# Moving the first query/key weight split into the normalisation block, with its buffers and semaphores given a longer life

A Trainium2 kernel in raw Bass, reviewed for correctness before it was run.

## The reference

~~~python
import math
import jax
import jax.numpy as jnp
from jax import lax
import numpy as np
D_MODEL = 1024
BATCH = 1
SEQ = 512
DEPTH = 1
DEC_BATCH = 8
DEC_SEQ = 4
PAST_LEN = 256
PAGE_SIZE = 128
HEAD_DIM = 64
N_HEADS_FOX = 8
N_HEADS_DIL = 8
W_FOX = N_HEADS_FOX * HEAD_DIM
W_DIL = N_HEADS_DIL * HEAD_DIM
D_MIX = W_FOX + W_DIL
N_IN = 3 * W_FOX + 3 * W_DIL + N_HEADS_FOX
DIL_CONFIGS = ((128, 1), (512, 4), (2048, 16))
MAX_WINDOW = 2048
Q_BLOCK = 128
N_BUCKETS = 32
MAX_DISTANCE = 2048
N_KEYS = 128
N_EXPERTS = N_KEYS * N_KEYS
PEER_HEADS = 8
PEER_TOPK = 16
D_QUERY = 256
PEER_BLOCK = 256
RMS_EPS = 1e-6
FORGET_BIAS_INIT = 3.0
kernel_name = "hymba_fox_dilated_peer_step"
def rmsnorm(x, g):
    x32 = x.astype(jnp.float32)
    y = x32 * lax.rsqrt(jnp.mean(x32 * x32, axis=-1, keepdims=True) + RMS_EPS)
    return (y * g.astype(jnp.float32)).astype(x.dtype)
def t5_bucket(dist):
    exact = N_BUCKETS // 2
    d32 = jnp.maximum(dist, 1).astype(jnp.float32)
    large = exact + (jnp.log(d32 / exact) / math.log(MAX_DISTANCE / exact) * (N_BUCKETS - exact)).astype(jnp.int32)
    return jnp.where(dist < exact, dist, jnp.minimum(large, N_BUCKETS - 1))
def dilation_bias(rel_bias, window, dil):
    span = window // dil
    dist = jnp.arange(span + 1, dtype=jnp.int32) * dil
    return rel_bias[t5_bucket(dist)].astype(jnp.float32)
def split_projection(xn, w_in, b_f):
    z = xn @ w_in
    lead = z.shape[:-1]
    cuts = [W_FOX, 2 * W_FOX, 3 * W_FOX, 3 * W_FOX + W_DIL, 3 * W_FOX + 2 * W_DIL, 3 * W_FOX + 3 * W_DIL]
    qa, ka, va, qb, kb, vb, fz = jnp.split(z, cuts, axis=-1)
    fox = lambda t: t.reshape(*lead, N_HEADS_FOX, HEAD_DIM)
    dil = lambda t: t.reshape(*lead, N_HEADS_DIL, HEAD_DIM)
    logf = jax.nn.log_sigmoid(fz.astype(jnp.float32) + b_f.astype(jnp.float32))
    return fox(qa), fox(ka), fox(va), dil(qb), dil(kb), dil(vb), logf
def fox_prompt(q, k, v, logf):
    b, s, h, dh = q.shape
    nb = s // Q_BLOCK
    scale = dh ** -0.5
    k32 = k.astype(jnp.float32)
    v32 = v.astype(jnp.float32)
    cum_t = jnp.cumsum(logf, axis=1).transpose(0, 2, 1)
    q_blocks = q.reshape(b, nb, Q_BLOCK, h, dh).transpose(1, 0, 2, 3, 4)
    c_blocks = cum_t.reshape(b, h, nb, Q_BLOCK).transpose(2, 0, 1, 3)
    k_pos = jnp.arange(s)
    def block(args):
        qi, ci, bi = args
        sc = jnp.einsum("bqhd,bkhd->bhqk", qi.astype(jnp.float32), k32) * scale
        sc = sc + ci[..., :, None] - cum_t[:, :, None, :]
        q_pos = bi * Q_BLOCK + jnp.arange(Q_BLOCK)
        sc = jnp.where(k_pos[None, :] <= q_pos[:, None], sc, -jnp.inf)
        p = jax.nn.softmax(sc, axis=-1)
        return jnp.einsum("bhqk,bkhd->bqhd", p, v32)
    o = lax.map(block, (q_blocks, c_blocks, jnp.arange(nb)))
    return o.transpose(1, 0, 2, 3, 4).reshape(b, s, h, dh)
def fox_sample(q, k_new, v_new, logf_new, k_past, v_past, logf_past):
    past = k_past.shape[1]
    n_new = q.shape[1]
    scale = q.shape[-1] ** -0.5
    q32 = q.astype(jnp.float32)
    cum = jnp.cumsum(jnp.concatenate([logf_past.astype(jnp.float32), logf_new], axis=1), axis=1).transpose(0, 2, 1)
    sc = jnp.concatenate([
        jnp.einsum("bqhd,bkhd->bhqk", q32, k_past.astype(jnp.float32)),
        jnp.einsum("bqhd,bkhd->bhqk", q32, k_new.astype(jnp.float32))], axis=-1) * scale
    sc = sc + cum[:, :, past:, None] - cum[:, :, None, :]
    q_pos = past + jnp.arange(n_new)
    k_pos = jnp.arange(past + n_new)
    sc = jnp.where(k_pos[None, :] <= q_pos[:, None], sc, -jnp.inf)
    p = jax.nn.softmax(sc, axis=-1)
    return (jnp.einsum("bhqk,bkhd->bqhd", p[..., :past], v_past.astype(jnp.float32))
            + jnp.einsum("bhqk,bkhd->bqhd", p[..., past:], v_new.astype(jnp.float32)))
def dilated_prompt_branch(q, k, v, bias, window, dil):
    b, s, h, dh = q.shape
    span = window // dil
    n = s // dil
    nb = -(-n // Q_BLOCK)
    n_pad = nb * Q_BLOCK
    def residue(t):
        return t.reshape(b, n, dil, h, dh).transpose(0, 2, 1, 3, 4)
    qr = jnp.pad(residue(q), ((0, 0), (0, 0), (0, n_pad - n), (0, 0), (0, 0)))
    qr = qr.reshape(b, dil, nb, Q_BLOCK, h, dh).astype(jnp.float32)
    def key_windows(t):
        tr = jnp.pad(residue(t), ((0, 0), (0, 0), (Q_BLOCK, n_pad - n), (0, 0), (0, 0)))
        tr = tr.reshape(b, dil, nb + 1, Q_BLOCK, h, dh)
        return jnp.concatenate([tr[:, :, :-1], tr[:, :, 1:]], axis=3).astype(jnp.float32)
    kw = key_windows(k)
    vw = key_windows(v)
    sc = jnp.einsum("brcqhd,brckhd->brchqk", qr, kw) * dh ** -0.5
    i = jnp.arange(Q_BLOCK)[:, None]
    j = jnp.arange(2 * Q_BLOCK)[None, :]
    dist = Q_BLOCK + i - j
    band = (dist >= 0) & (dist <= span)
    real = (jnp.arange(nb)[:, None, None] >= 1) | (j >= Q_BLOCK)[None]
    mask = band[None] & real
    sc = sc + bias[jnp.clip(dist, 0, span)].transpose(2, 0, 1)
    sc = jnp.where(mask[:, None], sc, -jnp.inf)
    m = jnp.max(sc, axis=-1, keepdims=True)
    p = jnp.exp(sc - m)
    den = jnp.sum(p, axis=-1)
    o = jnp.einsum("brchqk,brckhd->brcqhd", p / den[..., None], vw)
    lse = (m[..., 0] + jnp.log(den)).transpose(0, 1, 2, 4, 3)
    o = o.reshape(b, dil, n_pad, h, dh)[:, :, :n].transpose(0, 2, 1, 3, 4).reshape(b, s, h, dh)
    lse = lse.reshape(b, dil, n_pad, h)[:, :, :n].transpose(0, 2, 1, 3).reshape(b, s, h)
    return o, lse
def combine_dilations(outs, lses):
    w = jax.nn.softmax(jnp.stack(lses, axis=0), axis=0)
    return jnp.sum(w[..., None] * jnp.stack(outs, axis=0), axis=0)
def dilated_prompt(q, k, v, rel_bias):
    outs, lses = [], []
    for window, dil in DIL_CONFIGS:
        o, l = dilated_prompt_branch(q, k, v, dilation_bias(rel_bias, window, dil), window, dil)
        outs.append(o)
        lses.append(l)
    return combine_dilations(outs, lses)
def dilated_sample(q, k_ext, v_ext, n_buf, rel_bias):
    n_new = q.shape[1]
    dh = q.shape[-1]
    q32 = q.astype(jnp.float32)
    outs, lses = [], []
    for window, dil in DIL_CONFIGS:
        span = window // dil
        idx = n_buf + jnp.arange(n_new)[:, None] - jnp.arange(span + 1)[None, :] * dil
        valid = idx >= 0
        idx = jnp.maximum(idx, 0)
        kg = jnp.take(k_ext, idx, axis=1).astype(jnp.float32)
        vg = jnp.take(v_ext, idx, axis=1).astype(jnp.float32)
        sc = jnp.einsum("bqhd,bqjhd->bhqj", q32, kg) * dh ** -0.5
        sc = sc + dilation_bias(rel_bias, window, dil).T[:, None, :]
        sc = jnp.where(valid, sc, -jnp.inf)
        m = jnp.max(sc, axis=-1, keepdims=True)
        p = jnp.exp(sc - m)
        den = jnp.sum(p, axis=-1)
        outs.append(jnp.einsum("bhqj,bqjhd->bqhd", p / den[..., None], vg))
        lses.append((m[..., 0] + jnp.log(den)).transpose(0, 2, 1))
    return combine_dilations(outs, lses)
def merge_heads(o_fox, o_dil, g_fox, g_dil, w_out, dtype):
    lead = o_fox.shape[:-2]
    y = jnp.concatenate([rmsnorm(o_fox.reshape(*lead, W_FOX), g_fox),
                         rmsnorm(o_dil.reshape(*lead, W_DIL), g_dil)], axis=-1)
    return (y.astype(dtype) @ w_out).astype(dtype)
def peer(xn, w_query, sub_keys, u_tab, v_tab):
    lead = xn.shape[:-1]
    x2 = xn.reshape(-1, D_MODEL)
    t = x2.shape[0]
    nblk = -(-t // PEER_BLOCK)
    xb = jnp.pad(x2, ((0, nblk * PEER_BLOCK - t), (0, 0))).reshape(nblk, PEER_BLOCK, D_MODEL)
    half = D_QUERY // 2
    k1 = sub_keys[0].astype(jnp.float32)
    k2 = sub_keys[1].astype(jnp.float32)
    def block(xt):
        q = (xt @ w_query).astype(jnp.float32).reshape(PEER_BLOCK, PEER_HEADS, D_QUERY)
        s1 = jnp.einsum("thc,nc->thn", q[..., :half], k1)
        s2 = jnp.einsum("thc,nc->thn", q[..., half:], k2)
        v1, i1 = lax.top_k(s1, PEER_TOPK)
        v2, i2 = lax.top_k(s2, PEER_TOPK)
        cand = (v1[..., :, None] + v2[..., None, :]).reshape(PEER_BLOCK, PEER_HEADS, PEER_TOPK * PEER_TOPK)
        cidx = (i1[..., :, None] * N_KEYS + i2[..., None, :]).reshape(PEER_BLOCK, PEER_HEADS, PEER_TOPK * PEER_TOPK)
        top, pos = lax.top_k(cand, PEER_TOPK)
        eidx = jnp.take_along_axis(cidx, pos, axis=-1)
        g = jax.nn.softmax(top, axis=-1)
        hid = jnp.einsum("thkd,td->thk", u_tab[eidx].astype(jnp.float32), xt.astype(jnp.float32))
        a = g * jax.nn.gelu(hid, approximate=False)
        return jnp.einsum("thk,thkd->td", a, v_tab[eidx].astype(jnp.float32))
    out = lax.map(block, xb).reshape(nblk * PEER_BLOCK, D_MODEL)[:t]
    return out.reshape(*lead, D_MODEL).astype(xn.dtype)
def setup_inputs(seed: int = 0) -> dict:
    key = jax.random.key(seed)
    ks = jax.random.split(key, 24)
    f32 = jnp.float32
    n_pages = PAST_LEN // PAGE_SIZE
    n_used = DEC_BATCH * n_pages
    n_pool = n_used + max(1, n_used // 4)
    win_buf = min(MAX_WINDOW, PAST_LEN)
    def nrm(k, shape, scale):
        return jax.random.normal(k, shape, f32) * scale
    return {
        "x_prompt": nrm(ks[0], (BATCH, SEQ, D_MODEL), 1.0),
        "x_sample": nrm(ks[1], (DEC_BATCH, DEC_SEQ, D_MODEL), 1.0),
        "cache_k_fox": nrm(ks[2], (DEPTH, n_pool, PAGE_SIZE, N_HEADS_FOX, HEAD_DIM), 1.0),
        "cache_v_fox": nrm(ks[3], (DEPTH, n_pool, PAGE_SIZE, N_HEADS_FOX, HEAD_DIM), 1.0),
        "cache_logf_fox": jax.nn.log_sigmoid(FORGET_BIAS_INIT + nrm(ks[4], (DEPTH, n_pool, PAGE_SIZE, N_HEADS_FOX), 1.0)),
        "cache_k_win": nrm(ks[5], (DEPTH, DEC_BATCH, win_buf, N_HEADS_DIL, HEAD_DIM), 1.0),
        "cache_v_win": nrm(ks[6], (DEPTH, DEC_BATCH, win_buf, N_HEADS_DIL, HEAD_DIM), 1.0),
        "page_table": jax.random.permutation(ks[7], n_pool)[:n_used].reshape(DEC_BATCH, n_pages).astype(jnp.int32),
        "g_attn": 1.0 + nrm(ks[8], (DEPTH, D_MODEL), 0.02),
        "w_in": nrm(ks[9], (DEPTH, D_MODEL, N_IN), D_MODEL ** -0.5),
        "b_fgate": FORGET_BIAS_INIT + nrm(ks[10], (DEPTH, N_HEADS_FOX), 0.1),
        "g_out_fox": 1.0 + nrm(ks[11], (DEPTH, W_FOX), 0.02),
        "g_out_dil": 1.0 + nrm(ks[12], (DEPTH, W_DIL), 0.02),
        "w_out": nrm(ks[13], (DEPTH, D_MIX, D_MODEL), D_MIX ** -0.5),
        "rel_bias": nrm(ks[14], (N_BUCKETS, N_HEADS_DIL), 0.5),
        "g_ffn": 1.0 + nrm(ks[15], (DEPTH, D_MODEL), 0.02),
        "w_query": nrm(ks[16], (DEPTH, D_MODEL, PEER_HEADS * D_QUERY), D_MODEL ** -0.5),
        "sub_keys": nrm(ks[17], (DEPTH, 2, N_KEYS, D_QUERY // 2), (D_QUERY // 2) ** -0.5),
        "u_experts": nrm(ks[18], (DEPTH, N_EXPERTS, D_MODEL), D_MODEL ** -0.5),
        "v_experts": nrm(ks[19], (DEPTH, N_EXPERTS, D_MODEL), (PEER_HEADS * PEER_TOPK) ** -0.5),
        "g_final": 1.0 + nrm(ks[20], (D_MODEL,), 0.02),
    }
def reference(x_prompt, x_sample, cache_k_fox, cache_v_fox, cache_logf_fox, cache_k_win, cache_v_win,
              page_table, g_attn, w_in, b_fgate, g_out_fox, g_out_dil, w_out, rel_bias, g_ffn,
              w_query, sub_keys, u_experts, v_experts, g_final):
    hp = x_prompt
    hs = x_sample
    n_dec = x_sample.shape[0]
    win_prompt = min(MAX_WINDOW, x_prompt.shape[1])
    n_buf = cache_k_win.shape[2]
    kfp, vfp, lfp, kfs, vfs, lfs, kwp, vwp, kws, vws = [], [], [], [], [], [], [], [], [], []
    for l in range(DEPTH):
        qa, ka, va, qb, kb, vb, lf = split_projection(rmsnorm(hp, g_attn[l]), w_in[l], b_fgate[l])
        o_fox = fox_prompt(qa, ka, va, lf)
        o_dil = dilated_prompt(qb, kb, vb, rel_bias)
        hp = hp + merge_heads(o_fox, o_dil, g_out_fox[l], g_out_dil[l], w_out[l], hp.dtype)
        hp = hp + peer(rmsnorm(hp, g_ffn[l]), w_query[l], sub_keys[l], u_experts[l], v_experts[l])
        kfp.append(ka)
        vfp.append(va)
        lfp.append(lf)
        kwp.append(kb[:, -win_prompt:])
        vwp.append(vb[:, -win_prompt:])
        qa, ka, va, qb, kb, vb, lf = split_projection(rmsnorm(hs, g_attn[l]), w_in[l], b_fgate[l])
        k_past = cache_k_fox[l][page_table].reshape(n_dec, -1, N_HEADS_FOX, HEAD_DIM)
        v_past = cache_v_fox[l][page_table].reshape(n_dec, -1, N_HEADS_FOX, HEAD_DIM)
        lf_past = cache_logf_fox[l][page_table].reshape(n_dec, -1, N_HEADS_FOX)
        o_fox = fox_sample(qa, ka, va, lf, k_past, v_past, lf_past)
        o_dil = dilated_sample(qb, jnp.concatenate([cache_k_win[l], kb], axis=1),
                               jnp.concatenate([cache_v_win[l], vb], axis=1), n_buf, rel_bias)
        hs = hs + merge_heads(o_fox, o_dil, g_out_fox[l], g_out_dil[l], w_out[l], hs.dtype)
        hs = hs + peer(rmsnorm(hs, g_ffn[l]), w_query[l], sub_keys[l], u_experts[l], v_experts[l])
        kfs.append(ka)
        vfs.append(va)
        lfs.append(lf)
        kws.append(kb)
        vws.append(vb)
    y_prompt = rmsnorm(hp, g_final)
    y_sample = rmsnorm(hs, g_final)
    return (y_prompt, y_sample,
            jnp.stack(kfp), jnp.stack(vfp), jnp.stack(lfp),
            jnp.stack(kfs), jnp.stack(vfs), jnp.stack(lfs),
            jnp.stack(kwp), jnp.stack(vwp),
            jnp.stack(kws), jnp.stack(vws))
_drawn_inputs = setup_inputs
def setup_inputs(seed=0):
    import zlib
    import numpy as np
    out = dict(_drawn_inputs(seed))
    spreads = {}
    factors = {'g_out_fox': 16.925, 'g_out_dil': 17.678, 'g_ffn': 30.288, 'g_final': 8.715}
    for name, (base, spread) in spreads.items():
        noise = np.random.default_rng([zlib.crc32(name.encode()), seed]).standard_normal(out[name].shape)
        drawn = base * np.exp(spread * noise) if base else spread * noise
        out[name] = jnp.asarray(drawn.astype(out[name].dtype))
    for name, factor in factors.items():
        out[name] = (out[name] * factor).astype(out[name].dtype)
    return out
~~~

## The kernel before

This version passed the check below.

Parts that the change does not touch are left out, as marked.

~~~python
import math
import numpy as np
import concourse.bass as bass
from concourse import mybir
from contextlib import ExitStack
F32 = mybir.dt.float32
F32R = mybir.dt.float32r
U32 = mybir.dt.uint32
BF16 = mybir.dt.bfloat16
ACT = mybir.ActivationFunctionType
ALU = mybir.AluOpType
AX = mybir.AxisListType
P = 128
D = 1024
KD = D // P
SEQ, DEC_B, DEC_S, PAST = 512, 8, 4, 256
PAGE = 128
NS = DEC_B * DEC_S
NT = SEQ + NS
TT = SEQ // P + 1
NTP = TT * P
HALF = NT // 2
HD, NH = 64, 8
PAIRS = NH
NBK = 32
NEG = -1.0e30
EPS = 1e-6
NK = 128
TOPK = 16
DIST = SEQ + P
SCALE8 = HD ** 0.5
TD = SEQ - P
TDT = TD // P
CH = 32
NCH = TD // CH
GT = 4
NG = NK // GT
NSLOT = NH * TOPK
SG = P // NS
SR = NSLOT // SG
ROW = SG + 1
def rows(t):
    return P if t < TT - 1 else NS
def build(nc, A, O):
    ctx = ExitStack()
    persistent = ExitStack()
    def sem(name):
        return ctx.enter_context(nc.semaphore(name))
    def sb(stack, name, shape, dt=F32, side="left"):
        return stack.enter_context(nc.sbuf_tensor(name, shape, dt, side=side))
    def ps(stack, name, shape):
        return stack.enter_context(nc.psum_tensor(name, shape, F32))
    bias_dram = nc.dram_tensor("bias_rows", (2 * NH, DIST), F32, kind="Internal").ap()
    tile_dram = nc.dram_tensor("bias_tiles", (NH, P, SEQ), F32, kind="Internal").ap()
    cum_dram = nc.dram_tensor("cum_rows", (NH, SEQ), F32, kind="Internal").ap()
    logf_dram = nc.dram_tensor("logf_rows", (NH, NT), F32, kind="Internal").ap()
    gate_dram = nc.dram_tensor("gate_matrix", (NCH, P, NK, CH), F32, kind="Internal").ap()
    gelu_dram = nc.dram_tensor("hidden_values", (P, NK, TD), F32, kind="Internal").ap()
    with ctx:
# ... lines 60 to 75 left out
        def brief(name):
            brief_sems.append(nc.alloc_semaphore(name=name))
            return brief_sems[-1]
        def late_sem(name):
            late_sems.append(nc.alloc_semaphore(name=name))
# ... lines 81 to 83 left out
        NORM_SEMS = ("cleared", "squared", "meaned", "rooted", "inverted", "rowed", "turned", "split_hi", "split_lo", "chain")
        def pipelined_norm(sems, source, row_of, first_tiles, gain, stat, root, rtmp, sq, tp, hi, lo):
            cleared, squared, meaned, rooted, inverted, rowed, turned, split_hi, split_lo, chain = sems
            GROUPS = ((0, first_tiles), (first_tiles, TT))
            HALVES = 2 * TT
# ... lines 89 to 100 left out
            def half_split_hi(act):
                for n in range(HALVES):
                    t, k0 = n // 2, n % 2 * 4
                    r = rows(t)
                    act.wait_ge(turned, n + 1)
                    nc.scalar.activation(hi[:, k0:k0 + 4, t * P:t * P + r], tp[n % 3][:, :, :r], ACT.Copy).then_inc(split_hi, 1)
            def clear(dve):
                nc.vector.memset(stat[:], 1.0).then_inc(cleared, 1)
# ... lines 109 to 123 left out
            def half_split_lo(dve, n):
# ... lines 125 to 127 left out
                nc.vector.tensor_tensor(lo[:, k0:k0 + 4, t * P:t * P + r], tp[n % 3][:, :, :r],
                                        hi[:, k0:k0 + 4, t * P:t * P + r].bitcast(F32), ALU.subtract).then_inc(split_lo, 1)
            def first_group(dve):
                mean(dve, 0)
# ... lines 132 to 174 left out
        def token_rows_product(st, tag, xhi, xlo, w, wld, w_dram, widths, evacuate, acc):
            w_tiles = len(widths)
            whi = sb(st, tag + "_whi", [P, 2, KD, max(widths)], F32R)
            wlo = sb(st, tag + "_wlo", [P, 2, KD, max(widths)], F32R)
            hi_done, lo_done, mm_done, out_done = (brief(f"{tag}_{n}") for n in ("hi_done", "lo_done", "mm_done", "out_done"))
            def on_sync(sp):
                for chunk in range(2, w_tiles):
                    sp.wait_ge(lo_done, chunk - 1)
                    sp.dma_start(w[:, chunk % 2, :, :widths[chunk]], w_dram[chunk]).then_inc(wld[chunk % 2], 16)
            def on_scalar(act, chunks=range(w_tiles)):
                for chunk in chunks:
                    act.wait_ge(wld[chunk % 2], 16 * (chunk // 2 + 1))
                    if chunk >= 2:
                        act.wait_ge(mm_done, (chunk - 1) * TT)
                    u, n = chunk % 2, widths[chunk]
                    nc.scalar.activation(whi[:, u, :, :n], w[:, u, :, :n], ACT.Copy).then_inc(hi_done, 1)
            def split_lo(dve, chunk):
                dve.wait_ge(hi_done, chunk + 1)
                u, n = chunk % 2, widths[chunk]
                nc.vector.tensor_tensor(wlo[:, u, :, :n], w[:, u, :, :n], whi[:, u, :, :n].bitcast(F32),
                                        ALU.subtract).then_inc(lo_done, 1)
            def first_on_vector(dve):
                dve.sem_inc(out_done, TT)
                split_lo(dve, 0)
                split_lo(dve, 1)
            def on_vector(dve, between):
                for chunk in range(w_tiles):
                    for t in range(TT):
                        between(dve, chunk, t)
                        if t == 2 and 1 <= chunk < w_tiles - 1:
                            split_lo(dve, chunk + 1)
                        dve.wait_ge(mm_done, chunk * TT + t + 1)
                        evacuate(t, chunk, acc[t]).then_inc(out_done, 1)
            def on_tensor(pe, between):
                for chunk in range(w_tiles):
                    pe.wait_ge(lo_done, chunk + 1)
                    for t in range(TT):
                        between(pe, chunk, t)
                        pe.wait_ge(out_done, chunk * TT + t + 1)
                        for k in range(KD):
                            u, n = chunk % 2, widths[chunk]
                            last = mm3(acc[t][:, :n], xhi[:, k, t * P:(t + 1) * P], xlo[:, k, t * P:(t + 1) * P],
                                       whi[:, u, k, :n], wlo[:, u, k, :n], k == 0, k == KD - 1)
                        last.then_inc(mm_done, 1)
            return on_sync, on_scalar, first_on_vector, on_vector, on_tensor, mm_done, out_done
        attn = ExitStack()
        qkT = sb(attn, "qkT", [P, 2 * PAIRS, NT])
        v = sb(attn, "v", [P, TT, D])
        proj = ExitStack()
        xhi = sb(proj, "xhi", [P, KD, NTP], F32R)
        xlo = sb(proj, "xlo", [P, KD, NTP], F32R)
        w_qk = sb(proj, "pw", [P, 2, KD, P])
        bf = sb(proj, "bf", [P, NH])
        w_qk_loaded = [brief(f"p_wld{u}") for u in range(2)]
        f_ld = brief("f_ld")
        with ExitStack() as st:
            x_in = sb(st, "x_in", [P, TT, D])
            gain = sb(st, "a_gain", [P, D])
            sq = sb(st, "a_sq", [P, D])
            xr = sb(st, "a_rows", [P, 2, D])
            stat, root, rtmp = (sb(st, "a_" + n, [P, TT]) for n in ("stat", "root", "rtmp"))
            tp = [ps(st, f"a_tp{i}", [P, 4, P]) for i in range(3)]
            x_ld = [brief(f"x_ld{t}") for t in range(TT)]
            t_ld, t_clr, t_mm, t_ev, gain_ld, ident_ld, table_in = (brief("t_" + n) for n in ("ld", "clr", "mm", "ev", "gain", "ident", "table"))
            n_sems = [brief("a_" + n) for n in NORM_SEMS]
            block = st.enter_context(nc.Block())
            @block.sync
            def _(sp):
                sp.dma_start(ident[:], A["ident"]).then_inc(ident_ld, 16)
                for t in range(TT - 1):
                    sp.dma_start(x_in[:, t], A["x_prompt"][t * P:(t + 1) * P]).then_inc(x_ld[t], 16)
                    if t == 1:
                        sp.dma_start(gain[:], A["g_attn_row"].broadcast_to([P, D])).then_inc(gain_ld, 16)
                sp.dma_start(x_in[:NS, TT - 1], A["x_sample"]).then_inc(x_ld[TT - 1], 16)
                for u in range(2):
                    sp.dma_start(w_qk[:, u], A["w_qk"][u]).then_inc(w_qk_loaded[u], 16)
                sp.wait_ge(t_clr, 1)
                sp.dma_start(relw[:NBK, NH:], A["rel_bias"]).then_inc(t_ld, 16)
                sp.dma_start(relw[NBK:, :], A["row_kind"]).then_inc(t_ld, 16)
                sp.dma_start(onehot[:], A["bucket_onehot"]).then_inc(t_ld, 16)
                sp.dma_start(bf[:], A["b_f"].broadcast_to([P, NH])).then_inc(f_ld, 16)
            @block.gpsimd
            def _(pool):
                nc.gpsimd.memset(xhi[:, :, NT:].bitcast(F32), 0.0)
                nc.gpsimd.memset(xlo[:, :, NT:].bitcast(F32), 0.0)
            def source(t):
                return x_in[:rows(t), t]
            def row_of(t):
                return xr[:rows(t), t % 2]
            norm = pipelined_norm(n_sems, source, row_of, 2, gain, stat, root, rtmp, sq, tp, xhi, xlo)
            @block.scalar
            def _(act):
                def arrived(t):
                    act.wait_ge(x_ld[t], 16)
                act.wait_ge(n_sems[0], 1)
                nc.scalar.activation(root[:], stat[:], ACT.Sqrt).then_inc(table_in, 1)
                act.wait_ge(table_in, 1)
                norm["statistics"](act, arrived)
                norm["split_hi"](act)
            @block.vector
            def _(dve):
                nc.vector.memset(relw[:], 0.0).then_inc(t_clr, 1)
                norm["clear"](dve)
                def gain_here():
                    dve.wait_ge(gain_ld, 16)
                norm["first_group"](dve)
                gain_here()
                norm["scaled_rows"](dve)
            @block.tensor
            def _(pe):
                pe.wait_ge(ident_ld, 16)
                norm["turn"](pe, range(TT))
        V_WIDTHS = (256 + NH, 256, 256, 256)
        w_early = sb(proj, "pv_w", [P, 2, KD, V_WIDTHS[0]])
        w_loaded = [brief(f"pv_wld{u}") for u in range(2)]
        v_acc = []
        def keep_v(t, chunk, acc):
            if chunk == 0:
                nc.vector.tensor_tensor(gz[:, t], acc[:, 256:], bf[:], ALU.add)
            return nc.vector.tensor_copy(v[:, t, bass.ds(chunk * 256, 256)], acc[:, :256])
        v_loads, v_split_hi, v_split_first, v_evacuate, v_products, v_multiplied, v_kept = token_rows_product(
            proj, "pv", xhi, xlo, w_early, w_loaded, A["w_v"], V_WIDTHS, keep_v, v_acc)
        with ExitStack() as st:
            w = w_qk
            whi = sb(st, "pwhi", [P, 2, KD, P], F32R)
            wlo = sb(st, "pwlo", [P, 2, KD, P], F32R)
            kz = sb(st, "kz", [P, NT])
            kn = sb(st, "kn", [P, TT, P])
            zp = [ps(st, f"zp{i}", [P, 2, SEQ]) for i in range(2)]
            kp = ps(st, "kp", [P, 8, P])
            bp = ps(st, "bp", [2 * NH, DIST])
            wld = w_qk_loaded
            hi_done, lo_done, mm_done, ev_done, kt_done, kn_done, k_out = (
                brief("p_" + n) for n in ("hi_done", "lo_done", "mm_done", "ev_done", "kt_done", "kn_done", "k_out"))
            kcopied, kn_free = (brief("p_" + n) for n in ("kcopied", "kn_free"))
            k_outs = ((O["kfp"], O["kfs"]), (O["kwp"], O["kws"]))
            def project_on_sync(sp):
                with sp.Fori(0, NH - 1) as m:
                    for u in range(2):
                        sp.wait_ge(lo_done, 2 * m + u + 3)
                        sp.dma_start(w[:, u], A["w_qk"][2 * m + 2 + u]).then_inc(wld[u], 16)
                sp.dma_start(w_early[:, 0, :, 256:], A["w_f"]).then_inc(f_ld, 16)
                for u in range(2):
                    sp.dma_start(w_early[:, u, :, :256], A["w_v"][u]).then_inc(w_loaded[u], 16)
                sp.wait_ge(rows_done, 16)
                sp.dma_start(tile_dram, bass.AP(bias_dram.tensor, NH * DIST + P - 1, [[DIST, NH], [-1, P], [1, SEQ]])).then_inc(tiles_done, 16)
            def project_on_scalar(act):
                act.sem_inc(ev_done, 2)
                def split(m, u):
                    act.wait_ge(wld[u], 16 * m + 16)
                    act.wait_ge(mm_done, 2 * m + u + 1)
                    nc.scalar.activation(whi[:, u], w[:, u], ACT.Copy).then_inc(hi_done, 1)
                def turn(m, last):
                    split(m, 1)
                    act.wait_ge(mm_done, 2 * m + 3)
                    nc.scalar.activation(qkT[:, 2 * m, :].rearrange("p (a b) -> p a b", a=2),
                                         zp[0][:, :, :HALF], ACT.Copy).then_inc(ev_done, 1)
                    if last:
                        act.wait_ge(f_ld, 32)
                        v_split_hi(act, range(2))
                    else:
                        split(m + 1, 0)
                    act.wait_ge(mm_done, 2 * m + 4)
                    act.wait_ge(kt_done, m + 1)
                    act.wait_ge(kcopied, m + 1)
                    nc.scalar.activation(kz[:].rearrange("p (a b) -> p a b", a=2),
                                         zp[1][:, :, :HALF], ACT.Copy).then_inc(ev_done, 1)
                split(0, 0)
                with act.Fori(0, NH - 1) as m:
                    turn(m, False)
                turn(NH - 1, True)
            def keep_k(dve, m):
                dve.wait_ge(kt_done, m + 2)
                dve.wait_ge(kn_free, m + 1)
                nc.vector.tensor_copy(kn[:, 0:TT - 1], kp[:, 0:TT - 1])
                nc.vector.tensor_copy(kn[:NS, TT - 1], kp[:NS, TT - 1]).then_inc(kn_done, 1)
            def turn_k(pe, m):
                pe.wait_ge(ev_done, 2 * m + 4)
                pe.wait_ge(kn_done, m + 1)
                for t in range(TT):
                    r = rows(t)
                    last = nc.tensor.transpose(kp[:r, t, :], kz[:, t * P:t * P + r], ident[:])
                last.then_inc(kt_done, 1)
            def project_on_vector(dve):
                dve.sem_inc(lo_done, 2)
                dve.sem_inc(kn_done, 1)
                dve.sem_inc(kcopied, 1)
                def split(m, u):
                    dve.wait_ge(hi_done, 2 * m + u + 1)
                    nc.vector.tensor_tensor(wlo[:, u], w[:, u], whi[:, u].bitcast(F32), ALU.subtract).then_inc(lo_done, 1)
                def turn(m, last):
                    if last:
                        v_split_first(dve)
                    else:
                        split(m + 1, 0)
                    dve.wait_ge(ev_done, 2 * m + 4)
                    nc.vector.tensor_copy(qkT[:, 2 * m + 1, :], kz[:]).then_inc(kcopied, 1)
                    if not last:
                        split(m + 1, 1)
                        keep_k(dve, m)
                def rows_of_bias():
                    dve.wait_ge(t_mm, 2)
                    nc.vector.tensor_scalar(brow[:, :SEQ], bp[:, :SEQ], SCALE8, None, ALU.mult).then_inc(t_ev, 1)
                    nc.vector.tensor_scalar(brow[:, SEQ:], bp[:, SEQ:], SCALE8, None, ALU.mult).then_inc(t_ev, 1)
                split(0, 0)
                split(0, 1)
                rows_of_bias()
                with dve.Fori(0, NH - 1) as m:
                    turn(m, False)
                turn(NH - 1, True)
            def project_on_tensor(pe):
                pe.sem_inc(mm_done, 2)
                pe.sem_inc(kt_done, 1)
                def product(m, u):
                    pe.wait_ge(lo_done, 2 * m + u + 3)
                    pe.wait_ge(ev_done, 2 * m + u + 1)
                    for k in range(KD):
                        for f in range(2):
                            last = mm3(zp[u][:, f, :HALF], whi[:, u, k], wlo[:, u, k],
                                       xhi[:, k, f * HALF:(f + 1) * HALF], xlo[:, k, f * HALF:(f + 1) * HALF],
                                       k == 0, k == KD - 1)
                    last.then_inc(mm_done, 1)
                product(0, 0)
                pe.wait_ge(t_ld, 48)
                nc.tensor.matmul(bp[:, :SEQ], relw[:], onehot[:, :SEQ], start=True, stop=True).then_inc(t_mm, 1)
                nc.tensor.matmul(bp[:, SEQ:], relw[:], onehot[:, SEQ:], start=True, stop=True).then_inc(t_mm, 1)
                with pe.Fori(0, NH - 1) as m:
                    product(m, 1)
                    product(m + 1, 0)
                    turn_k(pe, m)
                product(NH - 1, 1)
            def project_on_gpsimd(pool):
                pool.sem_inc(kn_free, 1)
                pool.wait_ge(t_ev, 2)
                pool.dma_start(bias_dram, brow[:]).then_inc(rows_done, 16)
                for kind in range(2):
                    prompt_out, sample_out = k_outs[kind]
                    with pool.Fori(0, NH // 2) as j:
                        m = kind * (NH // 2) + j
                        pool.wait_ge(kn_done, m + 2)
                        pool.dma_start(prompt_out.rearrange("(t p) (c n) -> c p t n", p=P, n=P)[j], kn[:, 0:TT - 1]).then_inc(k_out, 16)
                        pool.dma_start(sample_out.rearrange("t (c n) -> c t n", n=P)[j], kn[:NS, TT - 1]).then_inc(k_out, 16)
                        pool.wait_ge(k_out, 32 * m + 32)
                        pool.sem_inc(kn_free, 1)
        with ExitStack() as st:
            v_acc += [ps(st, f"pv_acc{t}", [P, SEQ])[:, :V_WIDTHS[0]] for t in range(TT - 1)]
            lt = ps(st, "lt", [NH, 2, SEQ])
            v_acc.append(ps(st, f"pv_acc{TT - 1}", [P, SEQ])[:, :V_WIDTHS[0]])
            f_mm, f_act, f_dve, f_tr, f_out, cum_out = (brief("f_" + n) for n in ("mm", "act", "dve", "tr", "out", "cum"))
            def values_on_sync(sp):
                v_loads(sp)
# ... lines 426 to 470 left out
            def values_on_tensor(pe):
                def between(pe, chunk, t):
                    if (chunk, t) == (0, 0):
                        pe.wait_ge(ev_done, 2 * NH + 1)
                    if (chunk, t) == (0, 2):
                        turn_k(pe, NH - 1)
                    if (chunk, t) == (1, 4):
                        turn_logs(pe)
                def turn_logs(pe):
                    pe.wait_ge(f_dve, 9)
                    pe.wait_ge(kn_done, NH + 1)
                    for t in range(TT):
                        r = rows(t)
# ... lines 484 to 487 left out
        NPG = PAST // PAGE
        GB = 4
        UC = PAST + NS
# ... lines 491 to 498 left out
        T = sb(paged, "T", [P, 4, UC])
# ... lines 500 to 516 left out
        with ExitStack() as st:
            QB = TT - 1
            STEPS = PAIRS * QB
            E = sb(st, "E", [P, 4, 2, SEQ])
# ... lines 521 to 526 left out
            ET = sb(st, "ET", [P, 2, 2, SEQ])
            sqt = qkT[:, 0, :SEQ]
            S = [ps(st, f"S{i}", [P, SEQ]) for i in range(4)]
            TE = [ps(st, f"TE{u}", [P, SEQ]) for u in range(2)]
            OT = [ps(st, f"OT{i}", [P, SEQ]) for i in range(2)]
# ... lines 532 to 536 left out
            FOX = PAIRS // 2
# ... lines 538 to 573 left out
            def attend_on_sync(sp):
                sp.wait_ge(mm_done, 2 * NH + 2)
                sp.dma_start(causal[:], A["causal"]).then_inc(const_ld, 16)
                sp.wait_ge(cum_out, 16)
# ... lines 578 to 592 left out
                sp.wait_ge(tiles_done, 16)
                sp.wait_ge(k_out, 32 * NH)
                sp.wait_ge(v_kept, 5 * TT)
                for kind, (prompt_out, sample_out) in enumerate(((O["vfp"], O["vfs"]), (O["vwp"], O["vws"]))):
# ... lines 597 to 602 left out
            def attend_on_tensor(pe):
# ... lines 604 to 621 left out
                def turn(s):
                    pe.wait_ge(weighed, s + 1)
                    if s == 0:
                        pe.wait_ge(f_dve, 10)
                        pe.wait_ge(kn_done, NH + 1)
                    else:
                        by_scalar, by_vector = kept(s - 1)
# ... lines 629 to 666 left out
            def attend_on_vector(dve):
# ... lines 668 to 689 left out
                def split_lo(j):
                    dve.wait_ge(o_hi, j + 1)
                    nc.vector.scalar_tensor_tensor(mid_lo[:, j, :SEQ], OT[j % 2][:], gO[:, j:j + 1], mid_hi[:, j, :SEQ].bitcast(F32),
                                                   ALU.mult, ALU.subtract).then_inc(o_lo, 1)
                    if j % 4:
                        if j % 4 > 1:
# ... lines 696 to 711 left out
            def attend_on_scalar(act):
                act.wait_ge(const_ld, 16)
                nc.scalar.activation(causalr[:], causal[:], ACT.Copy)
                nc.scalar.activation(identr[:], ident[:], ACT.Copy).then_inc(const_ev, 1)
                def exponentials(s):
                    n = (s % QB + 1) * P
# ... lines 718 to 721 left out
                def split_hi(j):
# ... lines 723 to 728 left out
                    nc.scalar.activation(sqt if j % 4 else sqsum[:, j // 4], OT[j % 2][:], ACT.Square)
                    nc.scalar.activation(mid_hi[:, j, :SEQ], OT[j % 2][:], ACT.Copy, scale=gO[:, j:j + 1]).then_inc(o_hi, 1)
                exponentials(0)
                exponentials(1)
                for s in range(STEPS):
                    for u in range(2):
                        if kept_by_scalar(s, u):
                            out, acc = keep_turned(act, s, u)
                            nc.scalar.activation(out, acc, ACT.Copy).then_inc(kept_a, 1)
                    if s + 2 < STEPS:
                        exponentials(s + 2)
# ... lines 740 to 771 left out
        with ExitStack() as st:
# ... lines 773 to 779 left out
            L = sb(st, "sL", [P, 2, UC])
            E = sb(st, "sE", [P, 2, UC])
            ET = sb(st, "sET", [P, 2, NPG + 1, P])
# ... lines 783 to 786 left out
            S = [ps(st, f"sS{i}", [P, UC]) for i in range(2)]
            TP = [ps(st, f"sTP{i}", [P, NPG + 1, P]) for i in range(2)]
            OP = [ps(st, f"sOP{i}", [P, 512]) for i in range(2)]
            OS = [ps(st, f"sOS{i}", [NS, 512]) for i in range(2)]
# ... lines 791 to 865 left out
            def _(act):
# ... lines 867 to 872 left out
                for kind in range(2):
                    act.wait_ge(s["os"], 2 * kind + 2)
                    nc.scalar.activation(o_s[:, kind * 512:(kind + 1) * 512], OS[kind][:], ACT.Copy).then_inc(s["oev"], 1)
                act.wait_ge(s["stat"], 3)
                for kind in range(2):
# ... lines 878 to 881 left out
                act.wait_ge(s["turn"], 2)
                nc.scalar.activation(mid_hi[:, :, SEQ:], full_s[:], ACT.Copy).then_inc(s["turn"], 1)
            @block.tensor
            def _(pe):
# ... lines 886 to 947 left out
        LOOK = ROW + GT
# ... lines 949 to 959 left out
        UR = 4
# ... lines 961 to 968 left out
        GG = sb(pick, "GG", [P, TT, P])
# ... lines 970 to 979 left out
        with ExitStack() as st:
            CW = 256
            CHUNKS = D // CW
# ... lines 983 to 1002 left out
            def _(sp):
# ... lines 1004 to 1006 left out
                for chunk in range(2, CHUNKS):
                    sp.wait_ge(lo_done, chunk - 1)
                    sp.dma_start(w_out[:, chunk % 2], A["w_out"][chunk]).then_inc(w_out_loaded[chunk % 2], 16)
                for u in range(2):
# ... lines 1011 to 1015 left out
            def _(act):
                def split(chunk):
                    act.wait_ge(w_out_loaded[chunk % 2], 16 * (chunk // 2 + 1))
                    if chunk >= 2:
                        act.wait_ge(mm_done, (chunk - 1) * TT)
                    nc.scalar.activation(whi[:, chunk % 2], w_out[:, chunk % 2], ACT.Copy).then_inc(hi_done, 1)
                split(0)
                split(1)
# ... lines 1024 to 1027 left out
                for u in range(2):
                    act.wait_ge(w_q_loaded[u], 16)
                    nc.scalar.activation(q_hi[:, u], w_q[:, u], ACT.Copy).then_inc(q_split, 1)
                def arrived(t):
                    act.wait_ge(out_done, (CHUNKS - 1) * TT + t + 1)
# ... lines 1033 to 1035 left out
            def _(dve):
                def split(chunk):
                    dve.wait_ge(hi_done, chunk + 1)
                    nc.vector.tensor_tensor(wlo[:, chunk % 2], w_out[:, chunk % 2], whi[:, chunk % 2].bitcast(F32),
                                            ALU.subtract).then_inc(lo_done, 1)
                def add_to_h(chunk, t):
                    r = rows(t)
                    cols = slice(chunk * CW, (chunk + 1) * CW)
                    n = chunk * TT + t
                    dve.wait_ge(mm_done, n + 1)
                    nc.vector.scalar_tensor_tensor(partial[:r, n % 2], acc[t][:r, 0], mstat[:r, t, 0:1], h[:r, t, cols],
                                                   ALU.mult, ALU.add).then_inc(half_out, 1)
# ... lines 1048 to 1088 left out
            def _(pe):
                for chunk in range(CHUNKS):
                    pe.wait_ge(lo_done, chunk + 1)
                    for t in range(TT):
                        cols = slice(t * P, t * P + rows(t))
                        if chunk:
                            pe.wait_ge(out_done, (chunk - 1) * TT + t + 1)
                        for kind in range(2):
                            for k in range(4 * kind, 4 * kind + 4):
                                last = mm3(acc[t][:rows(t), kind], mid_hi[:, k, cols], mid_lo[:, k, cols],
                                           whi[:, chunk % 2, k], wlo[:, chunk % 2, k], k == 4 * kind, k == 4 * kind + 3)
                        last.then_inc(mm_done, 1)
                norm["turn"](pe, range(TT))
        nc.clear_and_free_semaphores(brief_sems + late_sems)
# ... lines 1103 to 1110 left out
        def u_split_hi(act, m, i, r):
            act.wait_ge(u_load[r], (m - r) * (16 // UR) + 16)
            act.wait_ge(h_mm, m + 1)
            nc.scalar.activation(uhi[:, i], uw[:, r], ACT.Copy).then_inc(u_hi, 1)
        def u_split_lo(pool, m, i, r):
            pool.wait_ge(u_hi, m + 1)
            nc.gpsimd.tensor_tensor(ulo[:, i], uw[:, r], uhi[:, i].bitcast(F32), ALU.subtract).then_inc(u_lo, 1)
        def hidden_product(pe, m, i, parts=(0, 1)):
            if 0 in parts:
# ... lines 1120 to 1137 left out
        RT = 4
        QX, GX = 16, 8
        MIX = QX - 3
        NI = NCH // 2
        GTI = (NK - RT * NH - QX - GX) // NI
# ... lines 1143 to 1146 left out
        TK = TT * TOPK
# ... lines 1148 to 1151 left out
        FIRST_DOTS = ROW
        TURN_ROWS = (ROW, ROW - 1)
        PAIR_ROWS = sum(TURN_ROWS)
        IN_TURNS = ((NI // 2 - 1) * PAIR_ROWS + 2 * ROW) * ROW
        LAST_DOTS = SR * ROW - FIRST_DOTS - IN_TURNS
        TAIL = FIRST_DOTS + IN_TURNS
# ... lines 1158 to 1187 left out
        with ExitStack() as st:
# ... lines 1189 to 1195 left out
            XF = sb(st, "XF", [P, 2, TOPK, TT], BF16)
            HK = TOPK // 2
            NC = HK * TOPK + HK
# ... lines 1199 to 1247 left out
            def route_on_gpsimd(pool):
                pool.sem_inc(qs["lo"], 4)
                pool.sem_inc(u_lo, 2)
                def split(n, u):
                    pool.wait_ge(qs["hi"], n + 1)
                    nc.gpsimd.tensor_tensor(wlo[:, u], w[:, u], whi[:, u].bitcast(F32), ALU.subtract).then_inc(qs["lo"], 1)
                def turn(j, last):
                    for u in range(2):
# ... lines 1256 to 1270 left out
            def route_on_scalar(act):
# ... lines 1272 to 1276 left out
                act.wait_ge(qs["clr"], 1)
                def split(n, u, j):
                    act.wait_ge(wld[u], 16 * j + 16)
                    act.wait_ge(qs["mm"], n + 1)
                    nc.scalar.activation(whi[:, u], w[:, u], ACT.Copy).then_inc(qs["hi"], 1)
                def turn(j, last):
                    for u in range(2):
# ... lines 1284 to 1286 left out
                        nc.scalar.activation(qT[:, u].rearrange("p (a b) -> p a b", a=2), zp[:, :, :HALF],
                                             ACT.Copy).then_inc(qs["ev"], 1)
                        u_split_hi(act, RT * j + 2 + u, u, (2 + u) % UR)
                        hidden_gelu(act, RT * j + u, u)
                        act.wait_ge(qs["smm"], n + 3)
                        act.wait_ge(qs["read"], j + 1)
                        nc.scalar.activation(sc[:, u, 0:TT - 1], sp_[:, 0:TT - 1], ACT.Copy)
                        nc.scalar.activation(sc[:NS, u, TT - 1], sp_[:NS, TT - 1], ACT.Copy).then_inc(qs["sev"], 1)
                        if not last:
                            split(n + 2, u, j + 1)
# ... lines 1297 to 1305 left out
                for e in range(QX):
# ... lines 1307 to 1309 left out
                    if e < 2:
                        act.wait_ge(qs["sev"], 2 * NH + 1)
                        act.wait_ge(x2r_spread, 16 * SG)
                        nc.scalar.activation(x2p[:, e], x2r[:, e], ACT.Copy).then_inc(gs["x2p"], 1)
                    if e == MIX:
                        act.wait_ge(qs["exin"], 1)
                        nc.scalar.activation(GG[:], GG[:], ACT.Exp).then_inc(qs["ex"], 1)
                    if e >= MIX:
                        act.wait_ge(gs["tr"], e - MIX + 1)
                        nc.scalar.activation(slotT[:, e - MIX], tp, ACT.Copy).then_inc(gs["trev"], 1)
            def route_on_tensor(pe):
                pe.sem_inc(qs["mm"], 2)
# ... lines 1322 to 1356 left out
            def route_on_vector(dve):
# ... lines 1358 to 1361 left out
                LINKS = 18
# ... lines 1363 to 1433 left out
                nc.vector.tensor_tensor(heads, heads, first[:].unsqueeze(2).broadcast_to([P, TT * NH, TOPK]),
                                        ALU.subtract).then_inc(qs["exin"], 1)
                nc.vector.scalar_tensor_tensor(eidx[:, :, 0:SG], I1[:, 0].rearrange("p (g k) -> p g k", k=SG), float(NK),
                                               I2[:, 0].rearrange("p (g k) -> p g k", k=SG), ALU.mult, ALU.add).then_inc(table_prep, 1)
# ... lines 1438 to 1450 left out
        RING, AHEAD = 4, 2
# ... lines 1452 to 1458 left out
        WIDE = 2 * GT
# ... lines 1460 to 1466 left out
        MID, FREED, SEAM, UNUSED = 17024, 63552, 99904, 162112
# ... lines 1468 to 1532 left out
        def round_v(act, m):
            source, landed, count = v_place(m)
            act.wait_ge(landed, count)
            nc.scalar.activation(vhi[:, m % GT], source, ACT.Copy).then_inc(xs["vhi"], 1)
        def rest_of_v(dve, m):
            dve.wait_ge(xs["vhi"], m + 1)
            nc.vector.tensor_tensor(vlo[:, m % GT], v_place(m)[0], vhi[:, m % GT].bitcast(F32), ALU.subtract).then_inc(xs["vlo"], 1)
        def round_a(act, m):
            where, _, i, _ = gates_of(m)
            act.wait_ge(xs["a"], m + 1)
            nc.scalar.activation(ahi[:, m % GT], gates[where][0][:, i], ACT.Copy).then_inc(xs["ahi"], 1)
        def rest_of_a(dve, m):
            where, _, i, _ = gates_of(m)
            dve.wait_ge(xs["ahi"], m + 1)
            nc.vector.tensor_tensor(alo[:, m % GT], gates[where][0][:, i], ahi[:, m % GT].bitcast(F32), ALU.subtract).then_inc(xs["alo"], 1)
        stored = [sem(f"g_stored{u}") for u in range(2)]
        GR = CH // 4
# ... lines 1550 to 1617 left out
        def gate_on_vector(dve):
# ... lines 1619 to 1634 left out
            def split_lo(m, i, r):
                dve.wait_ge(u_hi, m + 1)
                nc.vector.tensor_tensor(ulo[:, i], uw[:, r], uhi[:, i].bitcast(F32), ALU.subtract).then_inc(u_lo, 1)
            def turn(pair, half, last):
                j = 2 * pair + half
# ... lines 1640 to 1688 left out
        def gate_on_scalar(act):
# ... lines 1690 to 1704 left out
            def turn(pair, half, last):
# ... lines 1706 to 1714 left out
                def group(i):
# ... lines 1716 to 1721 left out
                    nc.scalar.activation(gst[:, u, :, 4 * r:4 * r + 4].rearrange("p i t -> p t i"), gp[i % 2][:],
                                         ACT.Copy).then_inc(gs["ev"], 1)
                    if i % 2 and i + 2 < N2:
                        first_one_hot(j, i + 2)
# ... lines 1726 to 1769 left out
        with ExitStack() as st:
# ... lines 1771 to 1779 left out
            LAST = TT - 2
# ... lines 1781 to 1833 left out
            def final_on_scalar(act):
# ... lines 1835 to 1842 left out
                def scale(t, g, gains, cols=slice(0, D)):
                    act.wait_ge(ns["inv"], g + 1)
                    act.wait_ge(ns["gain"], gains)
                    n = column[t]
                    nc.scalar.activation(h[:rows(t), t, cols], gained[:rows(t), t, cols], ACT.Copy, scale=ssq[:rows(t), n:n + 1]).then_inc(ns["y"], 1)
                act.wait_ge(xs["s0"], SR * SG + 1)
                nc.scalar.activation(h[:, 0], acc0[:], ACT.Copy).then_inc(ns["first"], 1)
                act.wait_ge(ns["set"], 1)
                nc.scalar.activation(root[:], ssq[:], ACT.Sqrt).then_inc(ns["root"], 1)
# ... lines 1852 to 1896 left out
            def value_on_scalar(act):
                act.wait_ge(gs["dot"], SR * ROW)
                nc.scalar.activation(acc0[:], h[:, 0], ACT.Copy).then_inc(xs["s0"], 1)
                for m in range(GT, NK):
                    act.wait_ge(xs["vmm"], m - GT + 1)
# ... lines 1902 to 2030 left out
def kernel(**inputs):
# ... lines 2032 to 2037 left out
    F = NH * HD
# ... lines 2039 to 2045 left out
    arrays = {
# ... lines 2047 to 2061 left out
        "slot_sum": np.tile(np.eye(NS, dtype=np.float32), (SG, 1)),
# ... lines 2063 to 2066 left out
        "iota": np.tile(np.arange(P, dtype=np.float32), (P, 1)),
# ... lines 2068 to 2074 left out
    A = {k[3:]: nc.dram_tensor(k, a.shape, mybir.dt.from_np(a.dtype), kind="ExternalInput").ap() for k, a in arrays.items()}
    O = {k: nc.dram_tensor("out_" + k, shape, F32, kind="ExternalOutput").ap() for k, shape in outs.items()}
# ... lines 2077 to 2086 left out
~~~

## The change

The first weight tile of the query/key projection is split into a rounded part and a remainder while the input normalisation block is still finishing, so TensorE can start `product(0, 0)` as soon as the projection begins. To allow this, `whi`, `wlo` and seven of the projection's semaphores are created before the normalisation block, the two buffers in `proj`. The two `split(0, 0)` calls leave the projection streams and run at the end of the scalar and vector streams of the normalisation block. Every later count and wait stays the same.

~~~diff
--- before.py
+++ after.py
@@ -226,8 +226,12 @@
         w_qk = sb(proj, "pw", [P, 2, KD, P])
         bf = sb(proj, "bf", [P, NH])
         w_qk_loaded = [brief(f"p_wld{u}") for u in range(2)]
         f_ld = brief("f_ld")
+        whi = sb(proj, "pwhi", [P, 2, KD, P], F32R)
+        wlo = sb(proj, "pwlo", [P, 2, KD, P], F32R)
+        hi_done, lo_done, mm_done, ev_done, kt_done, kn_done, k_out = (
+            brief("p_" + n) for n in ("hi_done", "lo_done", "mm_done", "ev_done", "kt_done", "kn_done", "k_out"))
         with ExitStack() as st:
             x_in = sb(st, "x_in", [P, TT, D])
             gain = sb(st, "a_gain", [P, D])
             sq = sb(st, "a_sq", [P, D])
@@ -270,8 +274,10 @@
                 nc.scalar.activation(root[:], stat[:], ACT.Sqrt).then_inc(table_in, 1)
                 act.wait_ge(table_in, 1)
                 norm["statistics"](act, arrived)
                 norm["split_hi"](act)
+                act.wait_ge(w_qk_loaded[0], 16)
+                nc.scalar.activation(whi[:, 0], w_qk[:, 0], ACT.Copy).then_inc(hi_done, 1)
             @block.vector
             def _(dve):
                 nc.vector.memset(relw[:], 0.0).then_inc(t_clr, 1)
                 norm["clear"](dve)
@@ -279,8 +285,10 @@
                     dve.wait_ge(gain_ld, 16)
                 norm["first_group"](dve)
                 gain_here()
                 norm["scaled_rows"](dve)
+                dve.wait_ge(hi_done, 1)
+                nc.vector.tensor_tensor(wlo[:, 0], w_qk[:, 0], whi[:, 0].bitcast(F32), ALU.subtract).then_inc(lo_done, 1)
             @block.tensor
             def _(pe):
                 pe.wait_ge(ident_ld, 16)
                 norm["turn"](pe, range(TT))
@@ -295,18 +303,14 @@
         v_loads, v_split_hi, v_split_first, v_evacuate, v_products, v_multiplied, v_kept = token_rows_product(
             proj, "pv", xhi, xlo, w_early, w_loaded, A["w_v"], V_WIDTHS, keep_v, v_acc)
         with ExitStack() as st:
             w = w_qk
-            whi = sb(st, "pwhi", [P, 2, KD, P], F32R)
-            wlo = sb(st, "pwlo", [P, 2, KD, P], F32R)
             kz = sb(st, "kz", [P, NT])
             kn = sb(st, "kn", [P, TT, P])
             zp = [ps(st, f"zp{i}", [P, 2, SEQ]) for i in range(2)]
             kp = ps(st, "kp", [P, 8, P])
             bp = ps(st, "bp", [2 * NH, DIST])
             wld = w_qk_loaded
-            hi_done, lo_done, mm_done, ev_done, kt_done, kn_done, k_out = (
-                brief("p_" + n) for n in ("hi_done", "lo_done", "mm_done", "ev_done", "kt_done", "kn_done", "k_out"))
             kcopied, kn_free = (brief("p_" + n) for n in ("kcopied", "kn_free"))
             k_outs = ((O["kfp"], O["kfs"]), (O["kwp"], O["kws"]))
             def project_on_sync(sp):
                 with sp.Fori(0, NH - 1) as m:
@@ -338,9 +342,8 @@
                     act.wait_ge(kt_done, m + 1)
                     act.wait_ge(kcopied, m + 1)
                     nc.scalar.activation(kz[:].rearrange("p (a b) -> p a b", a=2),
                                          zp[1][:, :, :HALF], ACT.Copy).then_inc(ev_done, 1)
-                split(0, 0)
                 with act.Fori(0, NH - 1) as m:
                     turn(m, False)
                 turn(NH - 1, True)
             def keep_k(dve, m):
@@ -375,9 +378,8 @@
                 def rows_of_bias():
                     dve.wait_ge(t_mm, 2)
                     nc.vector.tensor_scalar(brow[:, :SEQ], bp[:, :SEQ], SCALE8, None, ALU.mult).then_inc(t_ev, 1)
                     nc.vector.tensor_scalar(brow[:, SEQ:], bp[:, SEQ:], SCALE8, None, ALU.mult).then_inc(t_ev, 1)
-                split(0, 0)
                 split(0, 1)
                 rows_of_bias()
                 with dve.Fori(0, NH - 1) as m:
                     turn(m, False)
~~~

## The check

The check is the build for the chip, then a run in the instruction-level simulator with its race detector on. The run must end, and the outputs must be finite and agree with the reference within bounds. The ways it can end:

A. it passes
B. a data race: two accesses to the same memory (SBUF, PSUM or DRAM) that nothing orders, a PSUM bank conflict among them
C. a semaphore race: a wait that different increments can meet, or an increment or clear that is not ordered with a wait and can change what the wait sees
D. deadlock or hang: instructions wait on each other for ever, whether the build finds the cycle, the simulator stops, or the run times out
E. NaN or inf turns up in an output or on the way
F. wrong values: finite, but they differ from the reference by more than the check allows
G. a read of memory that was never written or still holds another tile's data, or an access out of bounds
H. the build refuses the kernel: no space, an operand or instruction that the hardware rules do not allow, or a check of the builder such as low-precision accumulation
I. the chip stops the program with an error

## The review, before the run

**Semaphore counts.**
- `lo_done`: the early subtract gives 1, `dve.sem_inc(lo_done, 2)` gives 3, and `split(0, 1)` gives 4. `product(0, 0)` and the first weight reload wait for 3, and the u=1 pair for 4. These are the old totals.
- The +1 and the +2 now sit in different blocks. The block boundary separates them. The kernel already relies on that boundary: GpSimd zeroes `xhi[:, :, NT:]` and no projection wait names that memset. Reaching 3 needs the subtract in any case, because the next vector increment follows it in queue order.
- `hi_done`: 1 early, then `split(0, 1)` makes 2, which is what vector `split(0, 1)` waits for. Safe.
- `mm_done`: the dropped `wait_ge(mm_done, 1)` was met by `pe.sem_inc(mm_done, 2)` and protected nothing on trip 0. `split(m + 1, 0)` still waits for 2m+3. Safe.
- `w_qk_loaded[0]`: 16 early, then 16 per reload. `split(1, 0)` waits for 32. Safe.

**Deadlock.** The `w_qk` loads are issued before `sp.wait_ge(t_clr, 1)` and depend on no compute. Scalar finishes `split_hi`, then waits for that load. Vector waits on `hi_done` last. No cycle.

**Early data.** Scalar reads `w_qk[:, 0]` after the load's full 16, and vector follows through `hi_done`. The reload of slot 0 waits for `lo_done` 3, after both reads. The arithmetic is unchanged.

**Space.** The normalisation block gains 16 KiB but stays below the projection's peak, and that peak is unchanged. If hidden code keeps `proj` open under the attention allocations, those rise by 16,384 bytes, so refusal is a small risk.

**Addresses.** This is the place that deserves the least trust. `project_on_*`, `values_on_*` and `attend_on_*` are plain functions with no `Block` of their own in the visible projection and value scopes. They appear to run as one block, with memory released by one phase and reused by the next under hand-written waits. Those waits are correct only for a particular layout.

Byte offsets per partition from the start of `proj`, ignoring padding:

| buffer | before | after |
|---|---|---|
| `xhi`, `xlo`, `w_qk`, `bf` | 0–49184 | same |
| `whi`, `wlo` | 99872–116256 | 49184–65568 |
| `pv_w` | 49184–66080 | 65568–82464 |
| `pv_whi` | 66080–82976 | 82464–99360 |
| `pv_wlo` | 82976–99872 | 99360–116256 |
| `kz`, `kn` | 116256–120992 | same |

The old `whi`/`wlo` bytes are now wholly inside `pv_wlo`. The value projection writes and reads `pv_wlo` through all four chunks, and the reads come after the last query/key product.

Something in attention appears to take the old bytes early. `attend_on_sync` starts with `sp.wait_ge(mm_done, 2 * NH + 2)` and then `sp.dma_start(causal[:], A["causal"])`. That count (2 + 16) means the query/key products are finished. It says nothing of the value products, which `v_multiplied` counts.

The wait is not needed for `w_qk`. `v_loads` has already waited for the value splits, which follow the last `w_qk` split on vector. Nor does it cover `kz`, which `turn_k(pe, NH - 1)` reads later. What it protects is `whi`/`wlo` against `product(NH - 1, 1)`. So `causal`, and probably `causalr` and `identr`, which scalar writes straight after `const_ld`, most likely lie in the old `whi`/`wlo` range.

At the new addresses the `causal` load can land while TensorE reads `pv_wlo`. Nothing visible orders these. `E` is safer, since its score products follow the value products in TensorE order.

The allocations of `causal` and the close of `proj` are not visible, so the overlap is inferred from the wait. If the wait is only pacing, or `causal` lies elsewhere, the change may pass. Wrong values would follow from the same overlap, but the race detector should report first.

Chances: A 0.22, B 0.60, C 0.03, D 0.02, E 0.01, F 0.03, G 0.02, H 0.06, I 0.01.

Forecast: B

## The result

The version failed with a data race.

~~~text
RaceCondition: Single-core race (core 0)
WRITE(causal) without proper synchronization with prior op READ(pv_wlo) which is PE instruction #1121, but this WRITE is only synchronized with PE instructions through #1095. The current op is SDMA packets on HWDGE queue of SP (qSPDynamicHW) engines 0,1,2,3,4,5,6,7,8,9,10,11,12,13,14,15 (#35 on engine 0).
Prior Instruction I-1646 :  PE Matmult out=[dt.float32@pv_acc1_set:[[512, 128], [1, 256]]] in=[dt.float32r@pv_wlo_set:[[4224, 128], [1, 256]], dt.float32r@xhi_set+128:[[5120, 128], [1, 128]]] start_tensor_calc=False stop_tensor_calc=False tile_size=(128, 128) tile_position=(0, 0) 
Current Instruction I-302 :  SP DMACopy wait:S[p_mm_done]>=18 out=[dt.float32@causal_set:[[128, 128], [1, 128]]] in=[dt.float32@in_causal_set:[[128, 128], [1, 128]]] queue=qSPDynamicHW mode=Copy oob_is_err=True cce_op=AluOpType.bypass single_packet=False ant_dge_precooked=True  update:S[a_const_ld]+=16
~~~

## The repair

A later version passed the same check. Against the failing version:

~~~diff
--- before.py
+++ after.py
@@ -221,20 +221,21 @@
         qkT = sb(attn, "qkT", [P, 2 * PAIRS, NT])
         v = sb(attn, "v", [P, TT, D])
         proj = ExitStack()
         xhi = sb(proj, "xhi", [P, KD, NTP], F32R)
         xlo = sb(proj, "xlo", [P, KD, NTP], F32R)
         w_qk = sb(proj, "pw", [P, 2, KD, P])
         bf = sb(proj, "bf", [P, NH])
         w_qk_loaded = [brief(f"p_wld{u}") for u in range(2)]
         f_ld = brief("f_ld")
-        whi = sb(proj, "pwhi", [P, 2, KD, P], F32R)
-        wlo = sb(proj, "pwlo", [P, 2, KD, P], F32R)
+        PARTS = 207072
+        whi = nc.alloc_sbuf_tensor_at("pwhi", [P, 2, KD, P], F32R, offset=PARTS)
+        wlo = nc.alloc_sbuf_tensor_at("pwlo", [P, 2, KD, P], F32R, offset=PARTS + 2 * KD * P * 4)
         hi_done, lo_done, mm_done, ev_done, kt_done, kn_done, k_out = (
             brief("p_" + n) for n in ("hi_done", "lo_done", "mm_done", "ev_done", "kt_done", "kn_done", "k_out"))
         with ExitStack() as st:
             x_in = sb(st, "x_in", [P, TT, D])
             gain = sb(st, "a_gain", [P, D])
             sq = sb(st, "a_sq", [P, D])
             xr = sb(st, "a_rows", [P, 2, D])
             stat, root, rtmp = (sb(st, "a_" + n, [P, TT]) for n in ("stat", "root", "rtmp"))
             tp = [ps(st, f"a_tp{i}", [P, 4, P]) for i in range(3)]
@@ -298,18 +299,19 @@
         v_acc = []
         def keep_v(t, chunk, acc):
             if chunk == 0:
                 nc.vector.tensor_tensor(gz[:, t], acc[:, 256:], bf[:], ALU.add)
             return nc.vector.tensor_copy(v[:, t, bass.ds(chunk * 256, 256)], acc[:, :256])
         v_loads, v_split_hi, v_split_first, v_evacuate, v_products, v_multiplied, v_kept = token_rows_product(
             proj, "pv", xhi, xlo, w_early, w_loaded, A["w_v"], V_WIDTHS, keep_v, v_acc)
         with ExitStack() as st:
             w = w_qk
+            sb(st, "pw_parts", [P, 4, KD, P])
             kz = sb(st, "kz", [P, NT])
             kn = sb(st, "kn", [P, TT, P])
             zp = [ps(st, f"zp{i}", [P, 2, SEQ]) for i in range(2)]
             kp = ps(st, "kp", [P, 8, P])
             bp = ps(st, "bp", [2 * NH, DIST])
             wld = w_qk_loaded
             kcopied, kn_free = (brief("p_" + n) for n in ("kcopied", "kn_free"))
             k_outs = ((O["kfp"], O["kfs"]), (O["kwp"], O["kws"]))
             def project_on_sync(sp):
~~~

## Which parts matter

Each of these was run through the same check:

- only the part of the repair at lines 230 to 231 (from `whi = sb(proj, "pwhi", [P, 2, KD, P], F32R)`) of the failing version: failed with a data race ("RaceCondition: Single-core race (core 0) / WRITE(kz) without proper synchronization with prior op READ(pwhi_49) which is DVE instruction #34, but this WRITE is only synchronized with DVE instructions through #31. / Prior Instruction I-2510 : DVE TensorTensor wait:S[p_hi_done]>=R[DVE_tmp_2507] out=[dt.float32r@pwlo_50_set:[[2048, 128], [1, 1024]]] in=[dt.float32@pw_set:[[2048, 128], [1, 1024]], dt.float32@pwhi_49_set:[[2048, 128], [1, 1024]]] op=AluOpType.subtract  update:S[p_lo_done]++1")
- only the part of the repair at lines 307 to 307 (from `kz = sb(st, "kz", [P, NT])`) of the failing version: was refused by the build ("AssertionError: ran out of SBUF while allocating tensor pw_parts (dt.float32[128, 4, 8, 128]); need 16384B, have 5888B (base=223456, top=229344) /   line 2080, in kernel: build(nc, A, O) /   line 307, in build: sb(st, "pw_parts", [P, 4, KD, P])")

## Why

The fault is the new place of `whi = sb(proj, "pwhi", ...)` and `wlo = sb(proj, "pwlo", ...)`. They are now allocated ahead of `w_early` and of the two buffers in `token_rows_product`. Together they take 16,384 bytes per partition, so `pv_w`, `pv_whi` and `pv_wlo` all move up by that much.

The refused part-run fixes the absolute addresses. It reports `base=223456` when `proj` holds 116,256 bytes, so `proj` starts at 107,200.

| | passing version | failing version |
|---|---|---|
| `pwhi`, `pwlo` | 207072–223456 | 156384–172768 |
| `pv_wlo` | 190176–207072 | 206560–223456 |

`pv_wlo` therefore covers all the bytes that `pwhi` and `pwlo` used to hold.

The attention phase reuses those bytes under a hand-written wait, `sp.wait_ge(mm_done, 2 * NH + 2)`. The value 18 is the initial 2 plus sixteen query/key products, the last being `product(NH - 1, 1)`. That ends the life of `pwhi` and `pwlo` on TensorE. The value products raise a different semaphore, the one returned as `v_multiplied`, and the printed wait of the `causal` load does not name it.

The message shows this: the DMA waits `S[p_mm_done]>=18` and is ordered with TensorE only through #1095, while the read of `pv_wlo` is #1121. The message does not say which wait gives #1095. If `mm3` is three multiplies and each transpose left out is one instruction, the last query/key product ends near #845 and chunk 1 of the value products near #1095, so an earlier wait on the sync queue probably gives it.

The printed operand has a row of 4224 = 2·8·264 elements and offset 0, so it is slot 0 with k = 0. `pv_acc1` and `xhi_set+128` give t = 1. In the failing layout that read covers 206560–207584. The passing layout had `pv_wlo` end at 207072. So if the detector compares bytes, `causal` reaches into the first 512 bytes of the old `pwhi`.

The repair has two necessary parts, as the part-runs decide.

- `alloc_sbuf_tensor_at` with `PARTS = 207072` puts `pwhi` and `pwlo` back at their old addresses while keeping them alive early. It also returns `pv_wlo` to 190176–207072. Alone it fails: the stack allocator does not reserve the fixed range, so `kz` starts at 207072, on top of `pwhi`. The run reports `WRITE(kz)` against `READ(pwhi_49)`.
- `sb(st, "pw_parts", [P, 4, KD, P])` reserves 4·8·128·4 = 16,384 bytes, so `kz` and `kn` start at 223456 again. Alone it is refused, because the bytes are then taken twice: `need 16384B, have 5888B`.

Together they cure the race. The `causal` bytes again lie over buffers whose last TensorE use is exactly what `mm_done` 18 covers. In the normalisation block the visible buffers end near 193308, below 207072, so the early split does not touch them.

The early split, the removed `split(0, 0)` calls and the earlier semaphore creation are unchanged by the repair and are not at fault.

The reported read most likely belongs to chunk 2: slot 0 serves chunks 0 and 2, chunk 0 is 264 wide, and the printed width is 256. `mm3` is left out, so this is not certain. The allocation of `causal` is left out too, so its exact address is inferred. A different repair, making the `causal` load wait for the value products, might also order this pair; it is not run, and other buffers in that range could need the same.

## On a chip

It could do harm on a chip: the load of `causal` could overwrite weight remainders that TensorE still has to multiply, giving wrong values without an error. The Trainium skill's page "Trainium Architecture — The Big Picture" says that engines run independently and that unsynchronised access to the same memory is a real hazard. No chip run is shown, so whether the timing would make the two meet is open.

## The review in hindsight

The review was right, and on the cause as well as the letter. The step that decided it was recomputing the byte offsets after the two allocations moved, which gave "The old `whi`/`wlo` bytes are now wholly inside `pv_wlo`". It then asked what `sp.wait_ge(mm_done, 2 * NH + 2)` protects, excluded `w_qk` and `kz`, and was left with `whi`/`wlo` against `product(NH - 1, 1)`.

It named the pair that the tool reported, the `causal` load against TensorE's reads of `pv_wlo`. It marked the address of `causal` as inferred, which was fair because that allocation is left out. The base printed in the part-run agrees with its table: 107200 + 99872 = 207072, the constant in the repair. No real flaw shows.

## What to carry to other kernels

When a buffer is allocated earlier or lives longer in a stack allocator, list the addresses of every later allocation before and after the move. For each wait that guards reused memory, check that it still names the last user of the bytes now at that address, even though the wait itself did not change. A tensor placed at a fixed offset also needs the stack allocator to keep out of that range while the tensor is in use, unless waits order the accesses of the two tensors; here the placement alone raced with `kz`.
